# A change to a kernel

A Trainium2 kernel in raw Bass. Each change is traced through the code before it is run; then its result is given, and at the end why.

## The inputs

From the reference program:

~~~python
D_MODEL = 1024
BATCH = 1
SEQ = 512
DEPTH = 2
N_MIXERS = 2
HEAD_DIM = 64
A_Q_HEADS = 12
A_KV_HEADS = 4
A_GROUP = A_Q_HEADS // A_KV_HEADS
WINDOW = 128
BLOCK = 128
SPAN = BLOCK + 2 * WINDOW
B_HEADS = 12
GRID_W = 64
NB_ROWS_MAX = 8
NB_COLS = 16
MEM_HEADS = 4
MEM_LEN = 256
N_BUCKETS = 32
MAX_DISTANCE = 128
D_FF = -(-8 * D_MODEL // (3 * 256)) * 256
RMS_EPS = 1e-6
A_IN = (A_Q_HEADS + 2 * A_KV_HEADS + MEM_HEADS) * HEAD_DIM
B_IN = (3 * B_HEADS + MEM_HEADS) * HEAD_DIM
MIX_WIDTH = (A_Q_HEADS + MEM_HEADS) * HEAD_DIM
NEG = -1e30
DEPTH_2 = 1
CHUNK = 64
RWKV_HEAD_DIM = 64
RWKV_WIDTH = D_MODEL
RWKV_HEADS = RWKV_WIDTH // RWKV_HEAD_DIM
CONV_WIDTH = D_MODEL
CONV_KERNEL = 31
DECAY_LORA = D_MODEL // 16
A_LORA = D_MODEL // 16
V_LORA = D_MODEL // 32
G_LORA = D_MODEL // 8
D_FF_2 = -(-8 * D_MODEL // (3 * 256)) * 256
N_IN_COLS = 3 * RWKV_WIDTH + 2 * CONV_WIDTH + 2 * D_MODEL
LN_EPS = 1e-5
GN_EPS = 64e-5
_drawn_inputs = setup_inputs
def setup_inputs(seed=0):
    out = dict(first_inputs(seed))
    for name, value in second_inputs(seed + 1).items():
        if name != "x":
            out[name + "_2"] = value
    return out
def setup_inputs(seed=0):
    import zlib
    import numpy as np
    out = dict(_drawn_inputs(seed))
    spreads = {}
    factors = {'sink_a': 8.0,
     'post_ffn_norm_2': 3.04,
     'decay_w1_2': 3.373,
     'decay_w2_2': 3.676,
     'gn_w_2': 4.063,
     'gn_b_2': 48.262,
     'conv_b_2': 8.0,
     'conv_ln_b_2': 36.916,
     'conv_ln_w_2': 5.798}
    for name, (base, spread) in spreads.items():
        noise = np.random.default_rng([zlib.crc32(name.encode()), seed]).standard_normal(out[name].shape)
        drawn = base * np.exp(spread * noise) if base else spread * noise
        out[name] = __import__('jax').numpy.asarray(drawn.astype(out[name].dtype))
    for name, factor in factors.items():
        out[name] = (out[name] * factor).astype(out[name].dtype)
    return out
~~~

## The kernel

This version passes the check below. Parts that the changes do not touch are left out, as marked.

~~~python
import numpy as np
import concourse.bass as bass
from concourse import mybir
from contextlib import ExitStack
P = 128
D = 1024
KD = D // P
TOK = 512
NT = TOK // P
HD = 64
HEADS = 12
MEM = 256
# ... lines 13 to 41 left out
    half = np.arange(P) // HD
# ... lines 43 to 45 left out
    half, exact = 16, 8
# ... lines 47 to 84 left out
    def __init__(self, src, kc, scale=None, split=False, by_side=False):
        self.src, self.kc, self.scale, self.split, self.by_side = src, kc, scale, split, by_side
class Linear:
    def __init__(self, name, version, per_group):
        self.name, self.version, self.per_group = name, version, per_group
        self.panels = []
def build(nc, t, out, scratch):
# ... lines 92 to 95 left out
    with ctx:
# ... lines 97 to 100 left out
        sg = Signals()
        base = 16512
# ... lines 103 to 110 left out
        ident = take("ident", [P, P])
# ... lines 112 to 116 left out
        ones_col = take("ones_col", [P, 8])
        eps = take("eps", [P, 8])
        tok_stat = take("tok_stat", [P, 2, 8])
# ... lines 120 to 134 left out
        x_res = take("x_res", [P, KD, TOK])
# ... lines 136 to 138 left out
        w_hi = [take(f"w_hi{i}", [P, KD, P], f32r) for i in range(2)]
        w_lo = [take(f"w_lo{i}", [P, KD, P], f32r) for i in range(2)]
# ... lines 141 to 144 left out
        h_hi = take("h_hi", [P, KD, TOK], f32r)
        h_lo = take("h_lo", [P, KD, TOK], f32r)
# ... lines 147 to 166 left out
        mix_out = at("mix_out", [P, KD, TOK], big)
        mix_sq = at("mix_sq", [P, KD, TOK], big + unit)
        pre_sq = at("pre_sq", [P, KD, TOK], big + 2 * unit)
# ... lines 170 to 181 left out
        u_r, u_k, u_v, u_w, u_kk, u_b = (at(f"u_{n}", [P, KD, TOK], big + i * unit)
                                         for i, n in enumerate(("r", "k", "v", "w", "kk", "b")))
# ... lines 184 to 209 left out
        end = max(ro, ffo + 8192, so + 12288 + 3072 + 2048, big + 98304 + 768 + 2048)
        assert end <= nc.sbuf_usable_end, (end, nc.sbuf_usable_end)
        ps = ctx.enter_context(nc.psum_tensor("ps", [P, 8, 512], f32))
        def vec(name, c, i=0):
            v = (V0[name] + i) * KD + c
            return vecs[:, v:v + 1]
# ... lines 216 to 219 left out
        def linear(name, version, per_group=1):
# ... lines 221 to 268 left out
        for scaled in (0, 1):
# ... lines 270 to 285 left out
        L = {}
# ... lines 287 to 299 left out
        used, hi_done, lo_done = sg["panel_used"], sg["w_hi_ready"], sg["w_lo_ready"]
        loaded = [sg[f"raw_loaded{i}"] for i in range(4)]
        bank_free = [sg[f"bank_free{i}"] for i in range(4)]
        hh, hl = sg["h_hi_ready"], sg["h_lo_ready"]
# ... lines 304 to 369 left out
        PAIRED = ("gu0", "q1", "gu1", "lora", "rwkv_out", "gu2")
# ... lines 371 to 384 left out
        split_slot = oldest_first(lambda p: (0, 1, 2, 3) if wide(p) else (0, 1))
# ... lines 386 to 390 left out
        loaded_at, count = [], [0] * 4
# ... lines 392 to 394 left out
        def freed(eng, g):
            eng.wait_ge(bank_free[g % 4], g // 4 + 1)
# ... lines 397 to 477 left out
        vec_loads.append((vec_rows[:, 2, :], taps_rows[0:P, :]))
        vec_loads.append((vec_rows[0:TAPS * KD - P, 3, :], taps_rows[P:TAPS * KD, :]))
        FIRST_LOADS = len(set(VECS[:16]))
# ... lines 481 to 486 stand in the diff
        T_KK = KD
        T_GATE = T_KK + KD
        r0 = L["rwkv_out"].g0
# ... lines 490 to 598 left out
        def _(pool):
# ... lines 600 to 631 left out
            def attention(layer):
# ... lines 633 to 638 left out
                        w = ul[i]["w"]
                        nc.gpsimd.tensor_copy(score[:, i % SCORE_BUFFERS, w:w + 1], ul[i]["sink"]).then_inc(sg["sink_put"], 1)
# ... lines 641 to 647 stand in the diff
                    put_sink(i)
                    if i % 8 == 7 and i > 15:
# ... lines 650 to 656 stand in the diff
                    scale_raw(0, 3)
# ... lines 658 to 674 stand in the diff
            attention(1)
            add_residual("out1", mix_out)
# ... lines 677 to 683 stand in the diff
            split_lo(L["conv_in"].p0 + 4)
# ... lines 685 to 724 left out
            for c in range(1, KD):
                pool.wait_ge(sg["y_scaled"], c + 1)
                nc.gpsimd.tensor_tensor(u_r[:, c, :], u_r[:, c, :], u_v[:, c, :], ALU.add).then_inc(sg["y_bonus"], 1)
            for c in range(KD):
                if c % 2 == 0:
                    split_lo(L["rwkv_out"].p0 + c // 2 + 4)
                pool.wait_ge(sg["z_sig"], 2 * (c + 1))
                nc.gpsimd.tensor_tensor(u_b[:, c, :], u_b[:, c, :], u_w[:, c, :], ALU.mult).then_inc(sg["conv_gated"], 1)
# ... lines 733 to 739 stand in the diff
        def _(act):
            nxt = [0]
            n = {"std": 0, "sq": 0, "ffn": 0}
            own = [0]
            def link(ins):
                own[0] += 1
                ins.then_inc(sg["act_own"], 1)
                act.wait_ge(sg["act_own"], own[0])
            def split_hi(upto):
# ... lines 749 to 764 left out
            def split_hi_half(name):
# ... lines 766 to 772 left out
                nc.scalar.activation(w_hi[split_slot[p]][:, 0:4, :], raw[:, raw_slot[p], 0:4, :], ACT.Copy).then_inc(sg["w_hi_half"], 1)
            def rows_high(bank, j0, j1):
# ... lines 775 to 783 stand in the diff
                    act.wait_ge(used, last)
                    if not (name in BEFORE_NORM and i == l.groups - 1):
                        split_hi(last + 2 + more)
                    yield i, (l.g0 + i) % 4
            def copy_out(name, dst, scale=1.0):
                for i, b in groups(name):
                    nc.scalar.activation(dst(i), ps[:, b, 0:dst(i).free_size()], ACT.Copy,
                                         scale=scale).then_inc(bank_free[b], 1)
# ... lines 792 to 799 left out
            def std(which=0, blocks=NT):
                n["std"] += 1
                act.wait_ge(sg["sums_done"], n["std"])
                nc.scalar.activation(tok_stat[:, 0, 0:blocks], ps[:, 4, 0:blocks], ACT.Sqrt, scale=1.0 / D,
                                     bias=eps[:, which:which + 1]).then_inc(sg["std_ready"], 1)
# ... lines 805 to 816 left out
            def prenorm_late(version, x_count, gain, name, permuted=False):
                act.wait_ge(used, last_reader[version - 1])
                for c in range(KD):
                    act.wait_ge(sg["x_new"], x_count + c + 1)
                    x, hi = x_res[:, c, :], h_hi[:, c, :]
                    if permuted:
                        x = x.rearrange("p (r c) -> p c r", c=GRID_C)
                        hi = hi.rearrange("p (c r) -> p c r", r=GRID_R)
                    nc.scalar.activation(hi, x, ACT.Copy, scale=gain(c)).then_inc(hh, 1)
                    nc.scalar.activation(pre_sq[:, c, :], x_res[:, c, :], ACT.Square).then_inc(sg["pre_sq"], 1)
                split_hi(L[name].p0 + (5 if name in PAIRED else 3))
                std()
            def evac_squares(name, dst, sq, permuted=False):
                for i, b in groups(name):
                    src, d, q = ps[:, b, :], dst[:, i, :], sq[:, i, :]
                    if permuted:
                        src = src.rearrange("p (c r) -> p r c", r=GRID_R)
                        d, q = (v.rearrange("p (r c) -> p r c", c=GRID_C) for v in (d, q))
                    nc.scalar.activation(q, src, ACT.Square).then_inc(sg["post_sq"], 1)
                    nc.scalar.activation(d, src, ACT.Copy).then_inc(bank_free[b], 1)
# ... lines 837 to 842 stand in the diff
                    if i % 2 == 0:
                        n["ffn"] += 1
                        freed(act, L["gu" + tag].g0 + i)
                        nc.scalar.activation(silu[:, f % 2, :], silu[:, f % 2, :], ACT.Silu).then_inc(sg["silu_ready"], 1)
                        if i == 0:
                            split_hi(L["gu" + tag].p0 + 6)
                    else:
                        act.wait_ge(sg["hid_ready"], n["ffn"])
                        nc.scalar.activation(hid_hi[:, f, :], hid[:, f % 2, :], ACT.Copy).then_inc(sg["hid_hi_ready"], 1)
                evac_squares("down" + tag, h_out, h_sq)
                std()
            def attention(layer):
                b0 = NU * layer
                ul = U[layer]
                def out_of(i):
                    if not turned_by_act(i):
                        return
                    u = ul[i]
                    act.wait_ge(sg["t_done"], b0 + i + 1)
                    if i >= PT_BUFFERS:
                        act.wait_ge(sg["pv_done"], b0 + i - PT_BUFFERS + 1)
                    for dst, src in turned_parts(u, i):
                        last = nc.scalar.activation(dst, src, ACT.Copy)
                    last.then_inc(sg["pt_by_act"], 1)
# ... lines 867 to 878 stand in the diff
                sinks_put = 0
                for i, u in enumerate(ul):
                    b = i % SCORE_BUFFERS
                    total = row_sum[:, u["tile"] % 4, 2 * u["blk"] + u["e"]:2 * u["blk"] + u["e"] + 1]
                    if i % 8 == 0 and i >= 32:
                        act.wait_ge(sg["o_spread"], 8 * layer + u["tile"] - 3)
                    act.wait_ge(sg["max_done"], b0 + i + 1)
                    if u["bias"] is None:
                        nc.scalar.activation(score[:, b, 0:u["w"]], ps[:, i % 4, 0:u["w"]], ACT.Exp,
                                             bias=row_max[:, b:b + 1], accum_out=total
                                             ).then_inc(sg["exp_done"], 1)
                    else:
# ... lines 891 to 894 left out
                        nc.scalar.activation(score[:, b, 0:w], score[:, b, 0:w], ACT.Exp, scale=-1.0,
                                             bias=row_max[:, b:b + 1], accum_out=total
# ... lines 897 to 957 left out
            act.wait_ge(hl, 2 * KD)
            for c in range(KD):
                nc.scalar.activation(pre_sq[:, c, :], x_res[:, c, :], ACT.Square).then_inc(sg["pre_sq"], 1)
# ... lines 961 to 963 left out
            weights_only("k0")
# ... lines 965 to 975 stand in the diff
            weights_only("qm1")
# ... lines 977 to 983 stand in the diff
            for k in range(KD):
                r = raw[:, raw_slot[p], k, :]
# ... lines 986 to 992 stand in the diff
                if c == 6:
# ... lines 994 to 996 left out
            act.wait_ge(used, last_reader[7])
# ... lines 998 to 1016 left out
            for i, b in groups("rkv"):
                which, c = RKV_ORDER[i // KD], i % KD
                nc.scalar.activation((u_r, u_k, u_v)[which][:, c, :], ps[:, b, :], ACT.Copy,
                                     scale=omu[:, which, c:c + 1]).then_inc(sg["rkv_own_part"], 1)
            def silu_of(c):
                act.wait_ge(sg["conv_scaled"], c + 1)
                nc.scalar.activation(u_w[:, c, :], u_kk[:, c, :], ACT.Silu, scale=vec("conv_ln_w_2", c),
                                     bias=vec("conv_ln_b_2", c)).then_inc(sg["t_ready"], 1)
# ... lines 1025 to 1035 left out
            def kk_norm_of(p):
                act.wait_ge(sg["kk_sums"], p + 1)
                if p >= 2:
                    act.wait_ge(sg["kk_rec"], p - 1)
# ... lines 1040 to 1046 stand in the diff
                act.wait_ge(sg["w_sig"], KD)
                act.wait_ge(sg["rk_kept"], 1)
# ... lines 1049 to 1098 left out
            for m, (kind, i) in enumerate(products):
                for half in range(2):
# ... lines 1101 to 1121 left out
                    if kind in ("v", "bk", "triT", "lv", "u") or (kind == "tri" and half == 1):
                        act.wait_ge(sg["product_done"], 2 * m + half + 1)
                        for dst, src in parts(kind, half, i, bank):
                            ins = nc.scalar.activation(dst, src, ACT.Copy)
# ... lines 1126 to 1137 left out
            for c in range(KD):
                if c == 1:
                    split_hi(L["rwkv_out"].p0 + 4)
                if c % 2 == 0:
# ... lines 1142 to 1155 stand in the diff
                nc.scalar.activation(out_s[:, i, 0:512], ps[:, i, :], ACT.Copy).then_inc(sg["out_ready0"], 1)
        @block.vector
        def _(dve):
            n = {"rms": 0, "spread": 0, "hid": 0, "step": 0, "post": 0, "gate": 0, "pre": 0, "scaled": 0}
            own = [0]
            def link(ins):
# ... lines 1162 to 1186 stand in the diff
                    else:
                        nc.vector.tensor_tensor(lo, a, hi, ALU.subtract).then_inc(hl, 1)
            def x_low_of_chunk(gain, c):
                dve.wait_ge(sg["x_hi_ready"], c + 1)
                nc.vector.scalar_tensor_tensor(x_lo[:, c, :], x_res[:, c, :], gain(c), x_hi[:, c, :].bitcast(f32),
                                               ALU.mult, ALU.subtract).then_inc(sg["x_lo_ready"], 1)
# ... lines 1193 to 1199 stand in the diff
                    hi, lo = (v.rearrange("p (c r) -> p c r", r=GRID_R) for v in (hi, lo))
                nc.vector.scalar_tensor_tensor(lo, x, gain(c), hi, ALU.mult, ALU.subtract).then_inc(hl, 1)
            def keep_spread(permuted=False, width=TOK):
                spread()
                kept, row = spread_s[:, 0:width], ps[:, 5, 0:width]
                if permuted:
                    kept = kept.rearrange("p (c r) -> p c r", r=GRID_R)
                    row = row.rearrange("p (r c) -> p c r", c=GRID_C)
                nc.vector.tensor_copy(kept, row).then_inc(sg["r_copied"], 1)
                n["copies"] = n.get("copies", 0) + 1
                dve.wait_ge(sg["r_copied"], n["copies"])
# ... lines 1211 to 1221 left out
            def sum_pre(c):
                n["pre"] += 1
                dve.wait_ge(sg["pre_sq"], n["pre"])
                if c:
                    acc = ps[:, 6, :]
                    a = pre_sq[:, 0, :] if c == 1 else acc
                    o = pre_sq[:, 0, :] if c == KD - 1 else acc
                    ins = nc.vector.tensor_tensor(o, pre_sq[:, c, :], a, ALU.add)
                    if c < KD - 1:
                        link(ins)
                    else:
                        ins.then_inc(sg["pre_sum"], 1)
            def residual(post, late=None, permuted=False):
                if post:
                    name, src, sq, gain = post
# ... lines 1237 to 1239 left out
                for c in range(KD + 3):
                    if post and c < KD:
# ... lines 1242 to 1245 left out
                        if c == 0:
                            dve.wait_ge(sg["post_scaled"], n["scaled"])
                            if name == "out2":
                                dve.wait_ge(sg["x_in_again"], 16)
                            nc.vector.tensor_tensor(x_res[:, 0, :], x_res[:, 0, :], src[:, 0, :], ALU.add
                                                    ).then_inc(sg["x_new"], 1)
                    if 3 <= c < KD + 3 and late:
                        low_of_chunk(late[0], x_res, late[1], c - 3, permuted)
# ... lines 1254 to 1260 stand in the diff
            def ffn(post, version, gain, tag):
                prenorm_late(post, version, gain)
                l = L["gu" + tag]
                def low_of(f):
                    dve.wait_ge(sg["hid_hi_ready"], n["hid"] + f + 1)
                    nc.vector.tensor_tensor(hid_lo[:, f, :], hid[:, f % 2, :], hid_hi[:, f, :].bitcast(f32),
                                            ALU.subtract).then_inc(sg["hid_lo_ready"], 1)
# ... lines 1268 to 1297 left out
                def out_of(i):
                    if turned_by_act(i):
                        return
                    dve.wait_ge(sg["t_done"], b0 + i + 1)
                    if i >= PT_BUFFERS:
                        dve.wait_ge(sg["pv_done"], b0 + i - PT_BUFFERS + 1)
                    for dst, src in turned_parts(ul[i], i):
                        last = nc.vector.tensor_copy(dst, src)
                    last.then_inc(sg["pt_by_dve"], 1)
# ... lines 1307 to 1365 left out
                nc.vector.tensor_copy(x_res[:, c, :], ps[:, 4 + c % 4, :]).then_inc(sg["x_new"], 1)
# ... lines 1367 to 1561 left out
            for m, (kind, i) in enumerate(products):
                for half in range(2):
# ... lines 1564 to 1592 left out
                    elif kind == "bonus":
# ... lines 1594 to 1596 left out
                        if i == 1 and half == 1:
                            dve.wait_ge(sg["y_std"], 1)
                            nc.vector.reciprocal(y_rstd[:, 0:48], y_var[:, 0:48]).then_inc(sg["y_rec"], 1)
                    elif kind == "ys" and half == 1 and not no_state(kind, i, half):
                        dve.wait_ge(sg["product_done"], 2 * m + 2)
                        link(nc.vector.tensor_tensor(state[:, :, :], state[:, :, :], heads(bank, whole), ALU.add))
# ... lines 1603 to 1613 stand in the diff
            nc.vector.reciprocal(y_rstd[:, 48:64], y_var[:, 48:64]).then_inc(sg["y_rec"], 1)
            dve.wait_ge(sg["rows_hi"], 5)
            nc.vector.tensor_tensor(rows_lo[0:16, 3 * P:], ps[0:16, Y_ROW_BANK, 3 * P:], rows_hi[0:16, 3 * P:].bitcast(f32),
                                    ALU.subtract).then_inc(sg["y_rows_lo"], 1)
# ... lines 1618 to 1658 left out
        def _(pe):
            n = {"sum": 0, "hid": 0, "post": 0, "t": 0, "copies": 0, "sq": 0, "step": 0, "out": 0, "pre": 0}
            def chunk_sums(src, first, last, blocks=NT):
                for j in range(blocks):
                    ins = nc.tensor.matmul(ps[:, 4, j:j + 1], src[:, j * P:(j + 1) * P], ones_col[:, 0:1],
                                           start=(first and j == 0), stop=(last and j == blocks - 1))
                if last:
                    n["sum"] += 1
                    ins.then_inc(sg["sums_done"], 1)
# ... lines 1668 to 1675 left out
            reader = []
# ... lines 1677 to 1685 left out
            def residual(sq):
                n["step"] += KD - 2
                pe.wait_ge(sg["sum_step"], n["step"])
                chunk_sums(sq[:, 0, :], True, False)
                n["out"] += KD
                pe.wait_ge(sg["post_sq"], n["out"])
# ... lines 1692 to 1698 stand in the diff
                        pe.wait_ge(sg["x_lo_ready"], k + 1)
# ... lines 1700 to 1707 stand in the diff
                        return m_hi[:, k, :], m_lo[:, k, :]
                    return h_hi[:, k, :], h_lo[:, k, :]
                f = DOWN_SPLIT[q] + k
                if i == 0:
# ... lines 1712 to 1723 stand in the diff
                    freed(pe, l.g0 + i - 4)
                pe.wait_ge(hi_done, l.p0 + 2)
                pe.wait_ge(lo_done, l.p0 + 2)
# ... lines 1727 to 1733 stand in the diff
                        last.then_inc(sg["pair_half"], 1)
            def project(name, width=TOK, between=None, within=None, gates_read=None, begun=False):
                l = L[name]
                if name in PAIRED and not begun:
                    pair_start(name)
                    for k in range(KD):
# ... lines 1740 to 1746 stand in the diff
                    for q in range(l.per_group):
                        p = l.p0 + i * l.per_group + q
# ... lines 1749 to 1752 left out
                        else:
                            pe.wait_ge(hi_done, p + 1)
                            pe.wait_ge(lo_done, p + 1)
                        for k in range(pan.kc):
                            if within and k == 4 and i in within:
                                within[i]()
# ... lines 1759 to 1769 stand in the diff
            IDLE_BANK = 7
            def keep_clock(width, times=1):
                for _ in range(times):
                    nc.tensor.matmul(ps[:, IDLE_BANK, 0:width], ident[:, :], vecs[:, 0:width], start=True, stop=True)
            def attention(layer):
                b0 = NU * layer
                v0 = 3 if layer == 0 else 6
# ... lines 1777 to 1806 left out
                def with_values(k):
# ... lines 1808 to 1813 left out
                    for j in range(count):
                        for e in range(2):
                            off, m, v = ul[k + e]["v"][j]
                            ins = nc.tensor.matmul(
# ... lines 1818 to 1835 left out
            def pre_sums():
# ... lines 1837 to 1851 stand in the diff
            def values(name, width=TOK, between=None):
                l = L[name]
                def turn(c):
                    freed(pe, l.g0 + c)
                    if V_FIRST[name] + c == 2:
                        pe.wait_ge(sg["x_new"], KD)
                    if V_FIRST[name] + c >= 2:
                        pe.wait_ge(sg["v_placed"], V_FIRST[name] + c - 1)
                    bank = 4 + 2 * (c % 2)
                    for w, (w0, m) in enumerate(V_WINDOWS[name]):
                        last = nc.tensor.transpose(ps[0:m, bank + w // 4, (w % 4) * P:(w % 4 + 1) * P],
                                                   v_chunk[c % 2][:, w0:w0 + m], ident[:, :])
                    last.then_inc(sg["v_turned"], 1)
                project(name, width, between={**(between or {}), **{i: (lambda c=i - 1: turn(c)) for i in range(1, l.groups)}})
                turn(l.groups - 1)
# ... lines 1867 to 1911 left out
            project("k0")
            values("v0")
# ... lines 1914 to 1921 stand in the diff
            project("qm1")
# ... lines 1923 to 2167 left out
            for c in range(KD + 3):
# ... lines 2169 to 2174 left out
                if c >= 3:
# ... lines 2176 to 2187 stand in the diff
                                                   x_res[:, 4 * half + q, i * P:(i + 1) * P], ident[:, :])
# ... lines 2189 to 2220 left out
~~~

## The check

Each version is built for the chip and then run in the instruction-level simulator with its race detector on. The run must end, and the outputs must be finite and agree with the reference within bounds. A version can fail by a data race, a semaphore race, a deadlock, NaN or inf, wrong values, a read of memory that it has not written, or a refusal by the build. The simulator fills memory that was never written with NaN and refuses most reads of bytes that still belong to an earlier tile.

## Change 1, to the kernel above

~~~diff
--- before.py
+++ after.py
@@ -481,6 +481,19 @@
         tmp_flat = [at(f"tmpf{i}", [P, TOK], x_off + 2112 * i)[:, :] for i in range(10)]
         out_s = at("out_s", [P, NT, D], big)
         conv_steps = [(c, s) for c0 in range(0, KD, 2) for s in range(TAPS) for c in (c0, c0 + 1)]
+        IN_HALVES = {"out0": 4, "out2": 12}
+        JOINTS = ("out0", "down0", "out1", "down1", "out2", "down2")
+        HALF = TOK // 2
+        def cols_of(half):
+            return slice(HALF * half, HALF * half + HALF)
+        def parts_before(version):
+            return sum(2 * KD if v in IN_HALVES.values() else KD for v in range(version))
+        def added_before(name):
+            return KD + scaled_before(name)
+        def scaled_before(name):
+            return sum(2 * KD if n in IN_HALVES else KD for n in JOINTS[:JOINTS.index(name)])
+        def tails_before(name):
+            return sum(2 for n in JOINTS[:JOINTS.index(name)] if n in IN_HALVES)
         BEFORE_NORM = ("out0", "down0", "out1", "down1", "out2", "down2")
         def ahead_of_norm(name):
             return 2 if name == "down1" else 3
@@ -641,7 +654,7 @@
                 def output(tile):
                     k = tile % 2
                     pool.wait_ge(sg["o_norm"], 8 * layer + tile + 1)
-                    pool.wait_ge(hh, KD * (3 if layer == 0 else 6) + tile + 1)
+                    pool.wait_ge(hh, parts_before(3 if layer == 0 else 6) + tile + 1)
                     nc.gpsimd.tensor_tensor(h_lo[:, tile, :], o_raw[k][:, :], h_hi[:, tile, :].bitcast(f32), ALU.subtract
                                             ).then_inc(hl, 1)
                 for i in range(NU):
@@ -650,7 +663,6 @@
                         output(i // 8 - 2)
                 output(6)
                 output(7)
-            added = [0]
             def add_residual(name, src):
                 if name == "down1":
                     split_lo(L[name].p1)
@@ -658,17 +670,22 @@
                     split_lo(L[name].p1 + 1)
                     scale_raw(3, KD)
                 split_lo(L[name].p1 + ahead_of_norm(name))
-                added[0] += 1
                 for c in range(1, KD):
-                    added[0] += 1
-                    pool.wait_ge(sg["post_scaled"], added[0])
+                    pool.wait_ge(sg["post_scaled"], scaled_before(name) + c + 1)
                     nc.gpsimd.tensor_tensor(x_res[:, c, :], x_res[:, c, :], src[:, c, :], ALU.add
                                             ).then_inc(sg["x_new"], 1)
+            def add_residual_in_halves(name, src):
+                split_lo(L[name].p1 + 2)
+                for half in range(2):
+                    for c in range(0 if half else 1, KD):
+                        pool.wait_ge(sg["post_scaled"], scaled_before(name) + KD * half + c + 1)
+                        x = x_res[:, c, cols_of(half)]
+                        nc.gpsimd.tensor_tensor(x, x, src[:, c, cols_of(half)], ALU.add).then_inc(sg["x_new"], 1)
             pool.wait_ge(sg["sink_loaded"], 16)
             nc.gpsimd.tensor_scalar(sinks[:, :], sinks[:, :], -1.0, None, ALU.mult).then_inc(sg["sinks_negated"], 1)
             pool.wait_ge(sg["sinks_negated"], 1)
             attention(0)
-            add_residual("out0", mix_out)
+            add_residual_in_halves("out0", mix_out)
             split_lo(L["gu0"].p1)
             add_residual("down0", h_out)
             split_lo(L["qm1"].p1 + 3)
@@ -677,7 +694,7 @@
             split_lo(L["gu1"].p1)
             add_residual("down1", h_out)
             split_lo(lora.p1)
-            pool.wait_ge(sg["x_new"], 8 * 5)
+            pool.wait_ge(sg["x_new"], added_before("out2"))
             pool.dma_start(scratch["x"], x_res[:, :, :]).then_inc(sg["x_out"], 16)
             pool.dma_start(wa2[0:64, :], t["decay_w2_2"][0]).then_inc(sg["w2a2_loaded"], 16)
             pool.dma_start(wa2[64:128, :], t["a_2_2"][0]).then_inc(sg["w2a2_loaded"], 16)
@@ -733,7 +750,7 @@
             split_lo(L["rwkv_out"].p1)
             split_lo(L["out2"].p1)
             pool.wait_ge(sg["x_in_again"], 16)
-            add_residual("out2", u_b)
+            add_residual_in_halves("out2", u_b)
             split_lo(L["gu2"].p1)
             add_residual("down2", h_out)
         @block.scalar
@@ -775,9 +792,9 @@
                 act.wait_ge(sg["head_rows_clear"], 2)
                 nc.scalar.activation(rows_hi[0:16, j0 * P:j1 * P], ps[0:16, bank, j0 * P:j1 * P], ACT.Copy
                                      ).then_inc(sg["rows_hi"], 1)
-            def groups(name):
+            def groups(name, count=None):
                 l = L[name]
-                for i in range(l.groups):
+                for i in range(count or l.groups):
                     last = l.p0 + (i + 1) * l.per_group
                     more = 1 if wide(last + 2) and wide(l.p0) else 0
                     split_hi(last + 1 + more)
@@ -837,6 +854,56 @@
                     if i == 5:
                         nc.scalar.activation(eps[:, 7:8], eps[:, 0:1], ACT.Sqrt)
                 split_hi(L[name].p1 + ahead_of_norm(name))
+            def joint_in_halves(name, dst, sq, gain, after):
+                l = L[name]
+                for i, b in groups(name, l.groups - 2):
+                    nc.scalar.activation(sq[:, i, :], ps[:, b, :], ACT.Square).then_inc(sg["post_sq"], 1)
+                    nc.scalar.activation(dst[:, i, :], ps[:, b, :], ACT.Copy).then_inc(bank_free[b], 1)
+                nc.scalar.activation(eps[:, 7:8], eps[:, 0:1], ACT.Sqrt)
+                split_hi(l.p1 + 2)
+                def out_of(i, half):
+                    b, part = (l.g0 + i) % 4, cols_of(half)
+                    if half:
+                        act.wait_ge(used, l.p0 + i + 1)
+                    else:
+                        act.wait_ge(sg["tail_done"], tails_before(name) + i - l.groups + 3)
+                    nc.scalar.activation(sq[:, i, part], ps[:, b, part], ACT.Square).then_inc(sg["post_sq"], 1)
+                    ins = nc.scalar.activation(dst[:, i, part], ps[:, b, part], ACT.Copy)
+                    if half:
+                        ins.then_inc(bank_free[b], 1)
+                    else:
+                        ins.then_inc(sg["tail_out"], 1)
+                def std_of(half):
+                    n["std"] += 1
+                    act.wait_ge(sg["sums_done"], n["std"])
+                    nc.scalar.activation(tok_stat[:, 0, 2 * half:2 * half + 2], ps[:, 4, 2 * half:2 * half + 2], ACT.Sqrt,
+                                         scale=1.0 / D, bias=eps[:, 0:1]).then_inc(sg["std_ready"], 1)
+                def high_of(c, half):
+                    act.wait_ge(sg["x_new"], added_before(name) + KD * half + c + 1)
+                    nc.scalar.activation(h_hi[:, c, cols_of(half)], x_res[:, c, cols_of(half)], ACT.Copy,
+                                         scale=gain(c)).then_inc(hh, 1)
+                def square_of(c, part):
+                    nc.scalar.activation(pre_sq[:, c, part], x_res[:, c, part], ACT.Square).then_inc(sg["pre_sq"], 1)
+                out_of(l.groups - 2, 0)
+                out_of(l.groups - 1, 0)
+                std_of(0)
+                for c in range(KD):
+                    high_of(c, 0)
+                    if c == 0:
+                        out_of(l.groups - 2, 1)
+                    if c == 3:
+                        out_of(l.groups - 1, 1)
+                    if c == 5:
+                        std_of(1)
+                    if c >= 4:
+                        square_of(c - 4, cols_of(0))
+                for c in range(KD):
+                    high_of(c, 1)
+                    if c == 3:
+                        split_hi(L[after].p0 + 3)
+                    square_of(c, cols_of(1) if c < 4 else slice(0, TOK))
+                split_hi(L[after].p0 + 5)
+                std()
             def ffn(tag):
                 for i, b in groups("gu" + tag):
                     f = i // 2
@@ -867,12 +934,12 @@
                 def raw_out(tile):
                     act.wait_ge(sg["pv_done"], b0 + 8 * tile + 8)
                     if tile >= 2:
-                        act.wait_ge(hl, KD * v0 + tile - 1)
+                        act.wait_ge(hl, parts_before(v0) + tile - 1)
                     nc.scalar.activation(o_raw[tile % 2][:, :], ps[:, 6 + tile % 2, :], ACT.Copy).then_inc(sg["o_raw"], 1)
                 def output(tile):
                     act.wait_ge(sg["o_norm"], 8 * layer + tile + 1)
                     if tile == 7:
-                        act.wait_ge(hl, KD * v0 + 7)
+                        act.wait_ge(hl, parts_before(v0) + 7)
                     nc.scalar.activation(h_hi[:, tile, :], o_raw[tile % 2][:, :], ACT.Copy).then_inc(hh, 1)
                 v0 = 3 if layer == 0 else 6
                 act.wait_ge(used, last_reader[2 if layer == 0 else 5])
@@ -965,11 +1032,9 @@
             values("v0")
             weights_only("qm0")
             attention(0)
-            evac_squares("out0", mix_out, mix_sq)
-            std()
-            prenorm_late(4, 8, lambda c: vec("norm_ffn_pre", c, 0), "gu0")
+            joint_in_halves("out0", mix_out, mix_sq, lambda c: vec("norm_ffn_pre", c, 0), "gu0")
             ffn("0")
-            prenorm_late(5, 16, lambda c: vec("norm_mix_pre", c, 1), "q1", permuted=True)
+            prenorm_late(5, added_before("down0"), lambda c: vec("norm_mix_pre", c, 1), "q1", permuted=True)
             weights_only("q1")
             weights_only("k1")
             values("v1")
@@ -977,7 +1042,7 @@
             attention(1)
             evac_squares("out1", mix_out, mix_sq, permuted=True)
             std()
-            prenorm_late(7, 24, lambda c: vec("norm_ffn_pre", c, 1), "gu1")
+            prenorm_late(7, added_before("out1"), lambda c: vec("norm_ffn_pre", c, 1), "gu1")
             ffn("1")
             p = lora.p0 + 3
             act.wait_ge(loaded[raw_slot[p]], loaded_at[p])
@@ -986,7 +1051,7 @@
                 last = nc.scalar.activation(r, r, ACT.Copy, scale=vec("mu_wag_2", k, 2))
             last.then_inc(sg["raw_scaled_g"], 1)
             for c in range(KD):
-                act.wait_ge(sg["x_new"], 32 + c + 1)
+                act.wait_ge(sg["x_new"], added_before("down1") + c + 1)
                 nc.scalar.activation(x_hi[:, c, :], x_res[:, c, :], ACT.Copy, scale=vec("pre_mix_norm_2", c)
                                      ).then_inc(sg["x_hi_ready"], 1)
                 nc.scalar.activation(pre_sq[:, c, :], x_res[:, c, :], ACT.Square).then_inc(sg["pre_sq"], 1)
@@ -1040,7 +1105,7 @@
                 nc.scalar.activation(head_stat[:, p % 2, 0, :], ps[:, 4, 0:16], ACT.Sqrt).then_inc(sg["kk_norm"], 1)
             def w_of(c):
                 act.wait_ge(sg["pre_w"], c + 1)
-                act.wait_ge(hl, KD * 9 + c + 1)
+                act.wait_ge(hl, parts_before(9) + c + 1)
                 nc.scalar.activation(u_w[:, c, :], ps[:, 4 + c % 3, :], ACT.Sigmoid,
                                      bias=vec("decay_w0_2", c)).then_inc(sg["w_sig"], 1)
             def decay_of(c):
@@ -1142,14 +1207,12 @@
                     act.wait_ge(sg[f"merge_in{c // 2}"], 16 * 6)
                 for gate in (u_kk, u_w):
                     nc.scalar.activation(gate[:, c, :], gate[:, c, :], ACT.Sigmoid).then_inc(sg["z_sig"], 1)
-            act.wait_ge(hl, KD * 11)
+            act.wait_ge(hl, parts_before(11))
             for c, b in groups("rwkv_out"):
                 act.wait_ge(sg["t_ready"], n["t"] + c + 1)
                 nc.scalar.activation(m_hi[:, c, :], u_kk[:, c, :], ACT.Copy).then_inc(hh, 1)
             n["t"] += KD
-            evac_squares("out2", u_b, u_k)
-            std()
-            prenorm_late(12, 40, lambda c: vec("pre_ffn_norm_2", c), "gu2")
+            joint_in_halves("out2", u_b, u_k, lambda c: vec("pre_ffn_norm_2", c), "gu2")
             ffn("2")
             for i in range(NT):
                 act.wait_ge(sg["out_t"], i + 1)
@@ -1162,25 +1225,25 @@
                 own[0] += 1
                 ins.then_inc(sg["dve_own"], 1)
                 dve.wait_ge(sg["dve_own"], own[0])
-            def rstd(blocks=NT):
+            def rstd(blocks=NT, first=0):
                 n["rms"] += 1
                 dve.wait_ge(sg["std_ready"], n["rms"])
-                nc.vector.reciprocal(tok_stat[:, 1, 0:blocks], tok_stat[:, 0, 0:blocks]).then_inc(sg["row_ready"], 1)
+                nc.vector.reciprocal(tok_stat[:, 1, first:blocks], tok_stat[:, 0, first:blocks]).then_inc(sg["row_ready"], 1)
             def spread():
                 n["spread"] += 1
                 dve.wait_ge(sg["spread_done"], n["spread"])
-            def sum_squares(sq):
-                for c in range(KD - 1):
+            def sum_squares(sq, count=KD - 1):
+                for c in range(count):
                     n["post"] += 1
                     dve.wait_ge(sg["post_sq"], n["post"])
                     if c:
                         dve.wait_ge(sg["sum_step"], n["step"])
                         nc.vector.tensor_tensor(sq[:, 0, :], sq[:, 0, :], sq[:, c, :], ALU.add).then_inc(sg["sum_step"], 1)
                         n["step"] += 1
-                n["post"] += 1
+                n["post"] += 1 if count == KD - 1 else 4
             def low(version, src, gain=None, width=TOK):
                 for c in range(KD):
-                    dve.wait_ge(hh, KD * version + c + 1)
+                    dve.wait_ge(hh, parts_before(version) + c + 1)
                     a, hi, lo = src[:, c, 0:width], h_hi[:, c, 0:width].bitcast(f32), h_lo[:, c, 0:width]
                     if gain:
                         nc.vector.scalar_tensor_tensor(lo, a, gain(c), hi, ALU.mult, ALU.subtract).then_inc(hl, 1)
@@ -1193,7 +1256,7 @@
             def low_of_chunk(version, src, gain, c, permuted=False):
                 if version == "x":
                     return x_low_of_chunk(gain, c)
-                dve.wait_ge(hh, KD * version + c + 1)
+                dve.wait_ge(hh, parts_before(version) + c + 1)
                 x, hi, lo = src[:, c, :], h_hi[:, c, :].bitcast(f32), h_lo[:, c, :]
                 if permuted:
                     x = x.rearrange("p (r c) -> p c r", c=GRID_C)
@@ -1254,7 +1317,54 @@
                 if late:
                     for c in range(KD):
                         sum_pre(c)
+            def joint_in_halves(post, version, late_gain):
+                name, src, sq, gain = post
+                l, base = L[name], scaled_before(post[0])
+                sum_squares(sq, KD - 2)
+                rstd(2)
+                spread()
+                def scale(c, half):
+                    part = cols_of(half)
+                    if not half and c >= KD - 2:
+                        dve.wait_ge(sg["tail_out"], tails_before(name) + c - KD + 3)
+                    else:
+                        freed(dve, l.g0 + c)
+                    nc.vector.scalar_tensor_tensor(src[:, c, part], src[:, c, part], gain(c), ps[:, (5, 7)[half], part],
+                                                   ALU.mult, ALU.mult).then_inc(sg["post_scaled"], 1)
+                def low_of(c, half):
+                    part = cols_of(half)
+                    dve.wait_ge(hh, parts_before(version) + KD * half + c + 1)
+                    nc.vector.scalar_tensor_tensor(h_lo[:, c, part], x_res[:, c, part], late_gain(c),
+                                                   h_hi[:, c, part].bitcast(f32), ALU.mult, ALU.subtract).then_inc(hl, 1)
+                for c in range(KD + 2):
+                    if c < KD:
+                        scale(c, 0)
+                    if c == 0:
+                        dve.wait_ge(sg["post_scaled"], base + 1)
+                        if name == "out2":
+                            dve.wait_ge(sg["x_in_again"], 16)
+                        x = x_res[:, 0, cols_of(0)]
+                        nc.vector.tensor_tensor(x, x, src[:, 0, cols_of(0)], ALU.add).then_inc(sg["x_new"], 1)
+                    if c >= 2:
+                        low_of(c - 2, 0)
+                    if c == 6:
+                        rstd(NT, 2)
+                spread()
+                for c in range(KD + 2):
+                    if c < KD:
+                        scale(c, 1)
+                    if c >= 2:
+                        low_of(c - 2, 1)
+                n["scaled"] += 2 * KD
+                n["pre"] += 4
+                for c in range(KD):
+                    sum_pre(c)
             def prenorm_late(post, version, gain, permuted=False):
+                if post[0] in IN_HALVES:
+                    joint_in_halves(post, version, gain)
+                    rstd()
+                    keep_spread()
+                    return
                 residual(post, (version, gain), permuted)
                 rstd()
                 keep_spread(permuted)
@@ -1603,11 +1713,11 @@
                         nc.vector.tensor_tensor(state[:, :, :], state[:, :, :], decay_end[:, :, i:i + 1].broadcast_to([P, KD, HD]),
                                                 ALU.mult).then_inc(bank_out[bank], 1)
             def low_of_y(c):
-                dve.wait_ge(hh, KD * 10 + c + 1)
+                dve.wait_ge(hh, parts_before(10) + c + 1)
                 nc.vector.tensor_tensor(h_lo[:, c, :], u_r[:, c, :], h_hi[:, c, :].bitcast(f32), ALU.subtract
                                         ).then_inc(hl, 1)
             def low_of_merged(c):
-                dve.wait_ge(hh, KD * 11 + c + 1)
+                dve.wait_ge(hh, parts_before(11) + c + 1)
                 nc.vector.tensor_tensor(m_lo[:, c, :], u_kk[:, c, :], m_hi[:, c, :].bitcast(f32), ALU.subtract
                                         ).then_inc(hl, 1)
             dve.wait_ge(sg["y_std"], 2)
@@ -1692,7 +1802,7 @@
                 chunk_sums(sq[:, KD - 1, :], False, True)
                 n["post"] += KD
                 token_spread("post_scaled", n["post"])
-            def operand(name, l, k, i, q):
+            def operand(name, l, k, i, q, half=0):
                 if name == "lora":
                     if i == 0:
                         pe.wait_ge(sg["x_hi_ready"], k + 1)
@@ -1700,8 +1810,8 @@
                     return x_hi[:, k, :], x_lo[:, k, :]
                 if l.version is not None:
                     if i == 0:
-                        pe.wait_ge(hh, KD * l.version + k + 1)
-                        pe.wait_ge(hl, KD * l.version + k + 1)
+                        pe.wait_ge(hh, parts_before(l.version) + KD * half + k + 1)
+                        pe.wait_ge(hl, parts_before(l.version) + KD * half + k + 1)
                     if name in ("mk0", "mv0", "mk1", "mv1"):
                         return mem_hi[int(name[2])][:, k, :], mem_lo[int(name[2])][:, k, :]
                     if name == "out2":
@@ -1712,12 +1822,12 @@
                     pe.wait_ge(sg["hid_hi_ready"], n["hid"] + f + 1)
                     pe.wait_ge(sg["hid_lo_ready"], n["hid"] + f + 1)
                 return hid_hi[:, f, :], hid_lo[:, f, :]
-            def three(g, p, k, a, width, first, end):
+            def three(g, p, k, a, part, first, end):
                 ah, al = a
-                wh, wl, bank = w_hi[split_slot[p]], w_lo[split_slot[p]], ps[:, g % 4, 0:width]
-                nc.tensor.matmul(bank, wh[:, k, :], ah[:, 0:width], start=first, stop=False)
-                nc.tensor.matmul(bank, wl[:, k, :], ah[:, 0:width], start=False, stop=False)
-                return nc.tensor.matmul(bank, wh[:, k, :], al[:, 0:width], start=False, stop=end)
+                wh, wl, bank = w_hi[split_slot[p]], w_lo[split_slot[p]], ps[:, g % 4, part]
+                nc.tensor.matmul(bank, wh[:, k, :], ah[:, part], start=first, stop=False)
+                nc.tensor.matmul(bank, wl[:, k, :], ah[:, part], start=False, stop=False)
+                return nc.tensor.matmul(bank, wh[:, k, :], al[:, part], start=False, stop=end)
             def pair_start(name):
                 l = L[name]
                 for i in range(2):
@@ -1727,7 +1837,7 @@
             def pair_chunk(name, k):
                 l = L[name]
                 for i in range(2):
-                    last = three(l.g0 + i, l.p0 + i, k, operand(name, l, k, i, 0), TOK, k == 0, k == KD - 1)
+                    last = three(l.g0 + i, l.p0 + i, k, operand(name, l, k, i, 0), slice(0, TOK), k == 0, k == KD - 1)
                     if k == KD - 1:
                         last.then_inc(used, 1)
                     if k == 3 and i == 0 and name in HALF_SPLIT:
@@ -1740,7 +1850,7 @@
                         pair_chunk(name, k)
                 if gates_read:
                     pe.wait_ge(*gates_read)
-                for i in range(2 if name in PAIRED else 0, l.groups):
+                for i in range(2 if name in PAIRED else 0, l.groups - 2 if name in IN_HALVES else l.groups):
                     g = l.g0 + i
                     if g >= 4:
                         freed(pe, g - 4)
@@ -1759,11 +1869,71 @@
                             if p in in_halves and k == 4:
                                 pe.wait_ge(hi_done, p + 1)
                                 pe.wait_ge(lo_done, p + 1)
-                            last = three(g, p, k, operand(name, l, k, i, q), width, q == 0 and k == 0,
+                            last = three(g, p, k, operand(name, l, k, i, q), slice(0, width), q == 0 and k == 0,
                                          q == l.per_group - 1 and k == pan.kc - 1)
                         last.then_inc(used, 1)
                     if between and i in between:
                         between[i]()
+            def joint_in_halves(name, sq, after):
+                l, a = L[name], L[after]
+                tail = (l.groups - 2, l.groups - 1)
+                n["step"] += KD - 3
+                def sums(half, c):
+                    if c in tail:
+                        pe.wait_ge(sg["post_sq"], n["out"] + KD - 1 + 2 * half + c - tail[0])
+                    else:
+                        pe.wait_ge(sg["sum_step"], n["step"])
+                    for j in (2 * half, 2 * half + 1):
+                        last = nc.tensor.matmul(ps[:, 4, j:j + 1], sq[:, c, j * P:(j + 1) * P], ones_col[:, 0:1],
+                                                start=(c == 0 and j == 2 * half), stop=(c == tail[1] and j == 2 * half + 1))
+                    if c != tail[1]:
+                        return
+                    n["sum"] += 1
+                    last.then_inc(sg["sums_done"], 1)
+                def spread(half):
+                    pe.wait_ge(sg["row_ready"], n["sum"])
+                    if not half and reader:
+                        pe.wait_ge(*reader.pop())
+                    for j in (2 * half, 2 * half + 1):
+                        last = nc.tensor.matmul(ps[:, (5, 7)[half], j * P:(j + 1) * P],
+                                                tok_stat[:, 1, j:j + 1].broadcast_to([P, P]), ident[:, :],
+                                                start=True, stop=True)
+                    last.then_inc(sg["spread_done"], 1)
+                for half in range(2):
+                    for i in tail:
+                        p = l.p0 + i
+                        if half:
+                            pe.wait_ge(sg["tail_out"], tails_before(name) + i - tail[0] + 1)
+                        else:
+                            freed(pe, l.g0 + i - 4)
+                            pe.wait_ge(hi_done, p + 1)
+                            pe.wait_ge(lo_done, p + 1)
+                        for k in range(KD):
+                            if not half and i == tail[0] and k == 5:
+                                sums(0, 0)
+                            if half and i == tail[0] and k == 3:
+                                sums(0, tail[0])
+                                sums(0, tail[1])
+                            if half and i == tail[1] and k == 1:
+                                spread(0)
+                            last = three(l.g0 + i, p, k, operand(name, l, k, i, 0), cols_of(half), k == 0, k == KD - 1)
+                        last.then_inc(used if half else sg["tail_done"], 1)
+                pair_start(after)
+                for half in range(2):
+                    for k in range(KD):
+                        for i in range(2):
+                            last = three(a.g0 + i, a.p0 + i, k, operand(after, a, k, i, 0, half), cols_of(half),
+                                         k == 0, k == KD - 1)
+                            if half and k == KD - 1:
+                                last.then_inc(used, 1)
+                        if not half and k == 1:
+                            for c in (0, tail[0], tail[1]):
+                                sums(1, c)
+                        if not half and k == 4:
+                            spread(1)
+                n["out"] += KD + 2
+                n["post"] += 2 * KD
+                reader.append((sg["post_scaled"], n["post"]))
             def all_freed(name):
                 for g in range(L[name].g0 + L[name].groups - 4, L[name].g0 + L[name].groups):
                     freed(pe, g)
@@ -1837,15 +2007,15 @@
                 n["pre"] += 1
                 pe.wait_ge(sg["pre_sum"], n["pre"])
                 chunk_sums(pre_sq[:, 0, :], True, True)
-            def project_late(name):
+            def project_late(name, begun=False):
                 n["copies"] += 1
                 late = lambda: token_spread("r_copied", n["copies"])
                 if name in PAIRED:
-                    project(name, between={2: pre_sums}, within={3: late})
+                    project(name, between={2: pre_sums}, within={3: late}, begun=begun)
                 else:
                     project(name, between={1: pre_sums, 2: late})
-            def ffn(tag):
-                project_late("gu" + tag)
+            def ffn(tag, begun=False):
+                project_late("gu" + tag, begun)
                 project("down" + tag)
                 n["hid"] += KF
                 residual(h_sq)
@@ -1914,8 +2084,8 @@
             project("qm0")
             attention(0)
             project("out0")
-            residual(mix_sq)
-            ffn("0")
+            joint_in_halves("out0", mix_sq, "gu0")
+            ffn("0", begun=True)
             project_late("q1")
             project("k1")
             values("v1")
@@ -2176,12 +2346,12 @@
                     pair_chunk("rwkv_out", c - 3)
             project("rwkv_out", gates_read=(sg["t_ready"], T_GATE + KD), begun=True)
             project("out2")
-            residual(u_k)
-            ffn("2")
+            joint_in_halves("out2", u_k, "gu2")
+            ffn("2", begun=True)
             all_freed("down2")
-            pe.wait_ge(sg["post_scaled"], 6 * KD)
+            pe.wait_ge(sg["post_scaled"], scaled_before("down2") + KD)
             for half in range(2):
-                pe.wait_ge(sg["x_new"], 6 * KD + 4 * half + 4)
+                pe.wait_ge(sg["x_new"], added_before("down2") + 4 * half + 4)
                 for i in range(NT):
                     for q in range(4):
                         last = nc.tensor.transpose(ps[:, NT * half + i, q * P:(q + 1) * P],
~~~

### Trace

1. Hunks in order.
- Helpers: `IN_HALVES` (out0 gives version 4, out2 gives 12), `cols_of`, `parts_before`, `added_before`, `scaled_before`, `tails_before`.
- Pool: the `hh` and `x_new` counts go through the helpers, `added` is removed, `add_residual_in_halves` serves out0 and out2.
- ACT: `groups(count)`; `joint_in_halves` (banks `(g0+i)%4` and 4; `tail_done`, `tail_out`, `post_sq`, `std_ready`, `hh`, `pre_sq`); recounted `hl` and `x_new` waits.
- DVE: `rstd(first)`, `sum_squares(count)`, `joint_in_halves` (banks 5 and 7, `post_scaled`, `hl`).
- PE: `operand(half)`, `three(part)`, `project` stops two groups early, `joint_in_halves` (banks 0 to 3, 4, 5, 7), `begun`, final waits.

2. Counts. `scaled_before`: out0 0, down0 16, out1 24, down1 32, out2 40, down2 56. `added_before`: 8, 24, 32, 40, 48, 64. The old constants 8, 16, 24, 32, 40 each gain 8 after out0. The final waits go from 48 to 64 for `post_scaled` and from 48+ to 64+ for `x_new`. The old `x_new` base before down2 was 8+5·8=48, and the new one is 48+16. `parts_before(5)`=48, (9)=80, (12)=104, (13)=120. Each joint posts 16 `hh`, 16 `hl`, 16 `x_new` (1 from DVE, 7+8 from Pool) and 16 `post_scaled`. The totals agree. Waits on these semaphores in left-out lines cannot be checked.

3. `x_new` has two incrementers. ACT waits for 9 at c=0. Could Pool's first increment meet that wait? Pool waits for `post_scaled` 2, posted by `scale(1,0)`, which follows DVE's add of chunk 0 on the Vector queue. The printed `residual` has this shape already, and the Trainium skill, page "PSUM — Partial Sum Buffer", gives VectorE a strict FIFO queue. Values 10 to 24 come from Pool alone, in order.

4. `post_sq`. ACT posts 6 full squares, then (6,h0)=7, (7,h0)=8, (6,h1)=9, (7,h1)=10. PE waits for `n["out"] + KD - 1 + 2*half + c - tail[0]`, which gives 7, 8, 9, 10. DVE counts 6+4=10 and PE adds `KD + 2`. `sum_step` is 5 on DVE (c=1..5) and `KD - 3`=5 on PE. These match.

5. Tail banks, with A=bank of group 6 and B=bank of group 7. PE order: 6h0, 7h0, 6h1, 7h1. ACT reads A half 0 after `tail_done` 1 (`i - 8 + 3`=1) while PE writes B. PE starts 6h1 after `tail_out` 1 and 7h1 after `tail_out` 2, each posted by the Copy that follows the Square. ACT reads half 1 after `used` p+1, posted at the end of that half. No overlap within one bank. The `start=True` of half 1 clears the bank's bits when half 0 is complete, so no sum is lost.

6. The gu pair. `pair_start` waits `freed(g0+i-4)` for i=0,1, which are groups 4 and 5 of out, so the pair uses the other two banks, if gu follows out directly in group numbering (left out). Half 0 runs k=0..7 to the end before the `start` of half 1. `used` is posted in half 1 only, once per panel. The `HALF_SPLIT` increment of `pair_chunk` is skipped here; the content of `HALF_SPLIT` is left out.

7. Bank 4. `sums(0,0)` starts at column 0 and clears the bits, so column 1 overwrites, and chunks 6 and 7 add. ACT `std_of(0)` reads columns 0:2. `sums(1,0)` starts at column 2 after `spread(0)`, which waited for `row_ready`, after `std_ready`. The later `pre_sums` come after `spread(1)` in the same way. The first write, `sums(0,0)`, waits for `sum_step`, which follows ACT squares issued after earlier bank 4 reads on ACT. Closed by those waits.

8. Bank 5 and bank 7. `spread(0)` writes bank 5 columns 0:256 after `reader.pop()`, and DVE reads them after `spread_done`. `spread(1)` writes bank 7 columns 256:512 with no reader wait. Who read bank 7 earlier? ACT `raw_out(7)` reads `ps[:, 6 + tile % 2]`, ordered through `row_ready`, `std_ready` and the ACT queue. DVE readers come before `rstd` on its queue. DVE reads bank 7 in `scale(c,1)` while `sum_pre` uses bank 6. The next bank 5 write follows `reader` (`post_scaled` 16). The next bank 7 write comes after matmuls that waited for `hl` of half 1, whose last value follows `scale(7,1)`.

9. `tok_stat`. `std_of(1)` writes `[0, 2:4]` and `rstd(2)` read `[0, 0:2]`: disjoint. `rstd(NT, 2)` writes `[1, 2:4]` and `spread(0)` reads `[1, 0:2]`: disjoint. The final `std()` writes `[0, 0:4]` after the pre sums, which follow both reciprocals on DVE through `pre_sum`. The final `rstd()` follows `spread(1)` through `sums_done`.

10. `h_hi` overwrite. The removed `prenorm_late(4)` waited `used >= last_reader[3]`. Can `high_of(c,0)` overwrite columns that out0 still reads? Its `x_new` chain needs `spread(0)`, issued inside 7h1, after every half 0 matmul; matmuls finish in program order per the Trainium skill, page "TensorE: Matmul & The Clock Gate". The matmuls still running read columns 256:512 only. `high_of(c,1)` follows `out_of(7,1)`, which waits `used` p1. `low_of` follows `hh`. out2 reads `m_hi`, and the same chain holds.

11. Deadlock. ACT after `high_of(0,0)` waits for 6h1, already done, and at c=3 for 7h1, which needs only `spread(0)`'s wait. PE pair k=0,1 needs `hh` and `hl` 1, 2. `low_of(1,0)` comes at DVE c=3, and `sums(1,7)` needs `post_sq` 10 after `high_of(3,0)`; both are reachable. `std_of(1)` follows `high_of(5,0)`, which needs `scale(5,0)`. DVE `rstd(NT,2)` at c=6 follows `low_of(4,0)`. PE k=2..4 needs `hl` up to chunk 4, posted before that `rstd`, and `spread(1)` waits for `row_ready` after it. DVE then does `scale(7,0)` and lows 5 to 7 before its own `spread()`. No cycle. `pair_start` needs panels gu p0, p0+1, which `split_hi(l.p1 + 2)` and `split_lo(p1 + 2)` cover if the argument is an exclusive bound. Those splits run before the tail panels are used, so they need free slots; `split_slot` offers four for wide panels, and `wide` is left out. The later `split_hi(p0+3)` and `(p0+5)` need the tail panels used. ACT issues `split_hi(p0+5)` after all `hh` posts, so the pair can finish. Pool next runs `split_lo(gu.p1)`.

12. `scale(c,1)` for c=6,7 waits `freed(dve, g0+c)`, posted by the half 1 Copy. `scale(c,0)` for these waits `tail_out` 1, 2. `pre_sq` posts: 4 halves, then 8. DVE offsets by 4, so chunk c is read at 5+c, its last write. `square_of` reads `x_res` after ACT's `x_new` wait for the same chunk and half; the full squares for c≥4 cover both halves, both already waited. `square_of` first writes `pre_sq` after `out_of(7,1)`, which waits for `used` p1, so after every matmul of out0 or out2 has finished reading. The operands are legal: one PSUM input per DVE op, none on Pool.

13. Forecast. The printed counts agree and each new access has an ordering line. The riskiest is `high_of(c,0)` writing `h_hi` while 7h1 still reads it, closed by `cols_of(half)` and the `x_new` wait through `spread(0)`. Next is the unguarded bank 7 write of `spread(1)`, closed by `row_ready`. Risk remains in left-out counts and slot logic. A pass is expected.

Verdict before the run: it passes the check (chance of passing: 66 in 100).

### Result

The version passed the check. It also gave the right result on a Trainium2 chip.

## Why change 1 passed

A near version failed with a data race:

~~~text
PsumBankConflict: PSUM bank conflict (core 0): PE WRITE(ps) and the earlier Activation READ(ps) both use PSUM bank 2, partitions 0-31, and nothing orders them: the earlier instruction is Activation instruction #208 and engine PE is only synchronized with Activation instructions through #203.
Prior Instruction I-2967 : ACT Activation out=[dt.float32@mix_out_97_set+3072:[[4096, 128], [1, 256]]] in=[dt.float32@ps_set+1024:[[4096, 128], [1, 256]], 0, 1, 0] func=ActivationFunctionType.Copy  update:S[tail_out]++1
[cut]
~~~

From that version to this one (the hunks that bear on the fault; 3 others are left out):

~~~diff
--- before.py
+++ after.py
@@ -1899,5 +1903,7 @@
                     for i in tail:
                         p = l.p0 + i
-                        if not half:
+                        if half:
+                            pe.wait_ge(sg["tail_out"], tails_before(name) + i - tail[0] + 1)
+                        else:
                             freed(pe, l.g0 + i - 4)
                             pe.wait_ge(hi_done, p + 1)
~~~

The most fragile place is the pair of tail groups, 6 and 7, whose banks are now filled in two halves. ScalarE reads columns 0:256 of `ps[:, b, part]` in `out_of(i, 0)`, and TensorE then writes columns 256:512 of the same bank. The columns are disjoint, but the Trainium skill, page "PSUM — Partial Sum Buffer", states that two engines on one bank and quadrant collide whatever columns they touch. That rule decides the case.

The line that keeps it right is `pe.wait_ge(sg["tail_out"], tails_before(name) + i - tail[0] + 1)` under `if half:`. For out0 it waits for 1 before group 6 and 2 before group 7; for out2, 3 and 4. Each value is posted by the Copy that follows the Square in `out_of`.

The near version had only `if not half:` there, so half 1 began with no wait. Its message names I-2967, the Copy of 256 columns from bank 2 into `mix_out` at offset 3072, which is chunk 6 (6·512), posting `tail_out`. The TensorE write is cut from the message; it is likely the first matmul of group 6, half 1, since its `post_sq` wait came only at `k == 3`. On a chip such a collision raises an error and can corrupt the read (not run).

The trace in hindsight. The forecast was right. Step 5 decided it: it found the `tail_out` waits before 6h1 and 7h1, posted by the Copy, and concluded that no two engines share a bank. The counts of steps 2, 4 and 12 recompute as written. Several points rested on left-out lines: waits elsewhere on the recounted semaphores (step 2), group numbering and `HALF_SPLIT` (step 6), and the bound of `split_hi` with the slot logic of `wide` (step 11). The pass settles these for the simulator, and the chip run gave the right result.

To carry over. When a PSUM accumulation is split into column halves of one bank, and ScalarE or VectorE reads the first half before the second is written, check that the matmuls of the second half are ordered after the last such read (for the tail groups here, by a wait on a semaphore posted by it), because disjoint columns do not avoid a bank collision.
